# A change to a kernel

A Trainium2 kernel in Tile. Each change is traced through the code before it is run; then its result is given, and at the end why.

## The inputs

From the reference program:

~~~python
D_MODEL = 1024
BATCH = 1
SEQ = 1024
DEPTH = 2
HEAD_DIM = 64
EPS = 1e-6
SWA_Q_HEADS = 8
SWA_KV_HEADS = 2
SWA_GROUP = SWA_Q_HEADS // SWA_KV_HEADS
WINDOW = 128
BLOCK = 128
SWA_WIDTH = SWA_Q_HEADS * HEAD_DIM
KV_WIDTH = SWA_KV_HEADS * HEAD_DIM
SSM_WIDTH = D_MODEL // 2
SSM_GROUP_CH = 16
SSM_GROUPS = SSM_WIDTH // SSM_GROUP_CH
SSM_STATE = 64
DT_MIN = 0.001
DT_MAX = 0.1
EVEN_IN = SWA_WIDTH + 2 * KV_WIDTH + SSM_WIDTH
EVEN_MIX = SWA_WIDTH + SSM_WIDTH
SB_HEADS = D_MODEL // HEAD_DIM
SB_WIDTH = SB_HEADS * HEAD_DIM
SB_BLOCK = 128
D_FF = -(-8 * D_MODEL // (3 * 256)) * 256
N_EVEN = (DEPTH + 1) // 2
N_ODD = DEPTH // 2
kernel_name = "hybrid_swa_s5_stickbreaking_trunk"
_drawn_inputs = setup_inputs
def setup_inputs(seed: int = 0) -> dict:
    key = jax.random.key(seed)
    ks = jax.random.split(key, 26)
    E, O, L = N_EVEN, N_ODD, DEPTH
    G, N, P = SSM_GROUPS, SSM_STATE, SSM_GROUP_CH
    n = jnp.arange(N, dtype=jnp.float32)
    log_dt = jax.random.uniform(ks[13], (E, G), jnp.float32,
                                math.log(DT_MIN), math.log(DT_MAX))
    return {
        "x": _normal(ks[0], (BATCH, SEQ, D_MODEL), 1.0),
        "even_norm": _gain(ks[1], (E, D_MODEL)),
        "even_w_in": _normal(ks[2], (E, D_MODEL, EVEN_IN), D_MODEL ** -0.5),
        "q_norm": _gain(ks[3], (E, HEAD_DIM)),
        "k_norm": _gain(ks[4], (E, HEAD_DIM)),
        "sinks": _normal(ks[5], (E, SWA_Q_HEADS), 0.5),
        "ssm_a_re": -0.5 * jnp.exp(0.02 * jax.random.normal(ks[6], (E, G, N), jnp.float32)),
        "ssm_a_im": jnp.pi * n + 0.01 * jax.random.normal(ks[7], (E, G, N), jnp.float32),
        "ssm_b_re": _normal(ks[8], (E, G, N, P), (2 * P) ** -0.5),
        "ssm_b_im": _normal(ks[9], (E, G, N, P), (2 * P) ** -0.5),
        "ssm_c_re": _normal(ks[10], (E, G, P, N), N ** -0.5),
        "ssm_c_im": _normal(ks[11], (E, G, P, N), N ** -0.5),
        "ssm_d": _normal(ks[12], (E, SSM_WIDTH), 0.5),
        "ssm_log_dt": log_dt,
        "ssm_w_glu": _normal(ks[14], (E, SSM_WIDTH, SSM_WIDTH), SSM_WIDTH ** -0.5),
        "ssm_b_glu": _normal(ks[15], (E, SSM_WIDTH), 0.02),
        "even_w_out": _normal(ks[16], (E, EVEN_MIX, D_MODEL), EVEN_MIX ** -0.5),
        "odd_norm": _gain(ks[17], (O, D_MODEL)),
        "odd_w_in": _normal(ks[18], (O, D_MODEL, 3 * SB_WIDTH), D_MODEL ** -0.5),
        "odd_w_out": _normal(ks[19], (O, SB_WIDTH, D_MODEL), SB_WIDTH ** -0.5),
        "ffn_norm": _gain(ks[20], (L, D_MODEL)),
        "ffn_w_gate": _normal(ks[21], (L, D_MODEL, D_FF), D_MODEL ** -0.5),
        "ffn_w_up": _normal(ks[22], (L, D_MODEL, D_FF), D_MODEL ** -0.5),
        "ffn_w_down": _normal(ks[23], (L, D_FF, D_MODEL), D_FF ** -0.5),
    }
def setup_inputs(seed=0):
    import zlib
    import numpy as np
    out = dict(_drawn_inputs(seed))
    spreads = {}
    factors = {'even_norm': 8.0,
     'q_norm': 8.0,
     'k_norm': 8.0,
     'sinks': 200.0,
     'ssm_a_re': 200.0,
     'ssm_b_re': 3.165,
     'ssm_b_im': 3.225,
     'ssm_c_re': 3.173,
     'ssm_c_im': 3.136,
     'ssm_w_glu': 2.765,
     'ssm_b_glu': 29.208,
     'odd_norm': 4.589,
     'ffn_norm': 2.827}
    for name, (base, spread) in spreads.items():
        noise = np.random.default_rng([zlib.crc32(name.encode()), seed]).standard_normal(out[name].shape)
        drawn = base * np.exp(spread * noise) if base else spread * noise
        out[name] = __import__('jax').numpy.asarray(drawn.astype(out[name].dtype))
    for name, factor in factors.items():
        out[name] = (out[name] * factor).astype(out[name].dtype)
    return out
~~~

## The kernel

This version passes the check below. Parts that the changes do not touch are left out, as marked.

~~~python
import math
from contextlib import ExitStack
import numpy as np
import concourse.bass as bass
import concourse.tile as tile
from concourse import mybir
from concourse._compat import with_exitstack
from concourse.masks import make_identity
# ... lines 9 to 14 stand in the diff
PSUM = bass.MemoryType.PSUM
DRAM = bass.MemoryType.DRAM
P = 128
DM = 1024
L = 1024
KD = DM // P
NT = L // P
EPS = 1e-6
NEG = -1.0e30
HD = 64
NQH = 8
G = 32
NS = 64
PC = 16
CH = 8
SW = 512
DFF = 2816
NF = DFF // P
SBH = 16
TWO_PI = 2.0 * math.pi
CW1 = float(np.float32(6.28125))
CW2 = float(np.float32(np.float64(np.frombuffer(
    (np.frombuffer(np.float32(TWO_PI - 6.28125).tobytes(), np.uint32) & 0xFFFFF000).tobytes(),
    np.float32)[0])))
CW3 = float(np.float32(TWO_PI - CW1 - CW2))
RND = 12582912.0
TABLES = {
    AF.Exp: "natural_log_exp_and_others",
    AF.Ln: "natural_log_exp_and_others",
# ... lines 44 to 46 left out
    AF.Silu: "silu_and_others",
}
class Trunk:
    def __init__(self, ctx, tc, io):
        self.tc, self.nc, self.io = tc, tc.nc, io
        nc = self.nc
        self.cp = ctx.enter_context(tc.tile_pool(name="const", bufs=1, side="left"))
        self.rawp = ctx.enter_context(tc.tile_pool(name="raw", bufs=3, side="left"))
        self.wp = ctx.enter_context(tc.tile_pool(name="w", bufs=3, side="left"))
        self.smp = ctx.enter_context(tc.tile_pool(name="small", bufs=4, side="left"))
        self.dp = ctx.enter_context(tc.tile_pool(name="scratch", bufs=1, space=DRAM))
# ... lines 58 to 63 stand in the diff
        want = TABLES[func]
        nosync = mybir.DependencyInfo(mybir.DependencyClass.NoSync, mybir.DependencyReason.DATA)
        if want != self.act_set:
            load = nc.scalar.preload_act_table_set(want)
            for u in self.act_users:
                tc.add_manual_dep(load.ins, u, nosync, reason="table set in use")
            if self.act_load is not None:
                tc.add_manual_dep(load.ins, self.act_load, nosync, reason="table set order")
            self.act_set, self.act_load, self.act_users = want, load.ins.name, []
        i = nc.scalar.activation(out=out, in_=in_, func=func, **kw)
        tc.add_manual_dep(i.ins, self.act_load, nosync, reason="table set loaded")
        self.act_users.append(i.ins.name)
        return i
    def bcast(self, dst, src):
        self.nc.sync.dma_start(out=dst, in_=src.partition_broadcast(P))
    def split(self, src, hi, lo):
        self.nc.scalar.activation(out=hi, in_=src, func=AF.Copy)
        self.nc.vector.tensor_tensor(out=lo, in0=src, in1=hi.bitcast(F32), op=ALU.subtract)
    def weight(self, src, a, b, pool=None):
        raw = self.rawp.tile([P, a, b], F32, tag="raw", name="raw")
        self.nc.sync.dma_start(out=raw, in_=src)
        w = (pool or self.wp).tile([P, 2, a, b], F32R, tag="w8", name="w8")
# ... lines 86 to 112 stand in the diff
            hi, lo = dst(kh)
            self.split(ps, hi, lo)
    def mm3(self, out, ah, al, bh, bl, start, stop):
        nc = self.nc
        nc.tensor.matmul(out, ah, bh, start=start, stop=False)
        nc.tensor.matmul(out, ah, bl, start=False, stop=False)
        nc.tensor.matmul(out, al, bh, start=False, stop=stop)
    def s5_common(self, cp, tp, psp):
        nc, io = self.nc, self.io
        def small(name, *shape):
            return cp.tile([P, *shape], F32, name=name)
        V, A = nc.vector, nc.scalar
# ... lines 125 to 129 left out
        for t in range(9):
            nc.vector.memset(tau[:, t:t + 1], float(t))
        dt = small("dt", G)
        self.bcast(dt, io["ssm_log_dt"][0])
        self.act(out=dt, in_=dt, func=AF.Exp)
        arai = tp.tile([G, 2, 2, NS], F32, name="arai")
        for i, nm in enumerate(("ssm_a_re", "ssm_a_im")):
            for h in range(2):
                nc.sync.dma_start(out=arai[:, i, h], in_=io[nm][0])
        ps = psp.tile([P, 2, G], F32, tag="B", name="ps_a")
# ... lines 140 to 142 left out
        V.tensor_copy(out=ar, in_=ps[:, 0])
        V.tensor_copy(out=ai, in_=ps[:, 1])
# ... lines 145 to 147 left out
        kk, r = small("kk", G), small("rr", G)
        V.tensor_scalar(out=kk, in0=th, scalar1=1.0 / TWO_PI, scalar2=RND, op0=ALU.mult, op1=ALU.add)
        V.tensor_scalar(out=kk, in0=kk, scalar1=-RND, scalar2=None, op0=ALU.add)
        V.scalar_tensor_tensor(out=r, in0=kk, scalar=-CW1, in1=th, op0=ALU.mult, op1=ALU.add)
        V.scalar_tensor_tensor(out=r, in0=kk, scalar=-CW2, in1=r, op0=ALU.mult, op1=ALU.add)
        V.scalar_tensor_tensor(out=r, in0=kk, scalar=-CW3, in1=r, op0=ALU.mult, op1=ALU.add)
        V.tensor_scalar(out=r, in0=r, scalar1=3.1415925, scalar2=-3.1415925, op0=ALU.min, op1=ALU.max)
# ... lines 155 to 174 left out
        V.tensor_scalar(out=ur[:, :, 1], in0=kk, scalar1=-2.0, scalar2=1.0, op0=ALU.mult, op1=ALU.add)
# ... lines 176 to 188 left out
        V.tensor_copy(out=pr[:, 0], in_=ur[:, :, 8])
        V.tensor_scalar(out=pi[:, 0], in0=ui[:, :, 8], scalar1=sgn, scalar2=None, op0=ALU.mult)
# ... lines 191 to 196 left out
        V.reciprocal(out=den, in_=den)
        V.tensor_scalar(out=lm, in0=lr[:, :, 1], scalar1=-1.0, scalar2=None, op0=ALU.add)
# ... lines 199 to 206 left out
        V.tensor_scalar(out=wi, in0=wi, scalar1=sgn, scalar2=None, op0=ALU.mult)
        V.tensor_scalar(out=li, in0=li, scalar1=sgn, scalar2=None, op0=ALU.mult)
# ... lines 209 to 226 left out
        x0, xs = small("x0", G, PC), small("xs", G, PC)
# ... lines 228 to 233 left out
        V.tensor_scalar(out=c0[:, :, 1], in0=c0[:, :, 1], scalar1=-1.0, scalar2=None, op0=ALU.mult)
        V.tensor_copy(out=c1[:, :, 0], in_=c0[:, :, 1])
        V.tensor_copy(out=c1[:, :, 1], in_=c0[:, :, 0])
        for src, dst in ((c0, x0), (c1, xs)):
            ps = psp.tile([P, 4, P], F32, tag="B", name="ps_c")
# ... lines 239 to 251 left out
    def s5_eighth(self, e, S, ep, psp, ut):
        nc = self.nc
        V, A, TT = nc.vector, nc.scalar, nc.vector.tensor_tensor
# ... lines 255 to 265 left out
        ps = psp.tile([P, 4, P], F32, tag="B", name="ps_v")
# ... lines 267 to 269 left out
        A.activation(out=el[:, :, 0:128], in_=ps, func=AF.Copy)
        A.activation(out=el[:, :, 128:192], in_=ps[:, :, 0:64], func=AF.Copy)
# ... lines 272 to 275 left out
        ps = psp.tile([P, 4, P], F32, tag="B", name="ps_k")
# ... lines 277 to 279 left out
        kp = ep.tile([PC, 4, 240], F32, tag="kp", name="kp")
        nc.gpsimd.memset(kp[:, :, 0:112], 0.0)
        TT(out=kp[:, :, 112:128], in0=ps[:PC, :, 0:16], in1=S["d16"][:, gs], op=ALU.add)
        A.activation(out=kp[:, :, 128:240], in_=ps[:PC, :, 16:128], func=AF.Copy)
        tp = ep.tile([P, 4, P], F32, tag="tp", name="tp", bufs=2)
# ... lines 285 to 287 left out
        st = ep.tile([P, 4, P], F32, tag="st", name="st")
# ... lines 289 to 302 left out
        pe = psp.tile([P, 4, P], F32, tag="B", name="ps_e")
        pw = psp.tile([P, 4, P], F32, tag="B", name="ps_w")
# ... lines 305 to 315 left out
        for j in range(4):
            V.tensor_tensor_scan(out=gv[:, j], data0=S["mg"][:, g0 + j, 8:9].to_broadcast([P, P]),
                                 data1=sv[:, j], initial=0.0, op0=ALU.mult, op1=ALU.add)
        A.activation(out=gw[0:64], in_=gv[64:128], func=AF.Copy)
        A.activation(out=gw[64:128], in_=gv[0:64], func=AF.Copy)
        V.memset(hv[:, :, 0:1], 0.0)
        TT(out=sv, in0=gw, in1=st, op=ALU.mult)
        TT(out=gv, in0=gv, in1=ct, op=ALU.mult)
        TT(out=hv[:, :, 1:128], in0=gv[:, :, 0:127], in1=sv[:, :, 0:127], op=ALU.subtract)
        py = psp.tile([P, 4, P], F32, tag="Y", name="ps_y", bufs=2)
        for j in range(4):
            nc.tensor.matmul(py[:, j], ut[:, j], tp[:, j], start=True, stop=False)
# ... lines 328 to 330 left out
    def even(self, right):
        nc, io, tc = self.nc, self.io, self.tc
        V, A, TT = nc.vector, nc.scalar, nc.vector.tensor_tensor
        w_in = io["even_w_in"][0].rearrange("(k p) n -> p k n", p=P)
        es = ExitStack()
        def pool(name, bufs=1, side="left", **kw):
            return es.enter_context(tc.tile_pool(name=name, bufs=bufs, side=side, **kw))
        psp = pool("psE", 3, space=PSUM)
        cpool = pool("s5c")
        qp = pool("qkv")
        utp = pool("ut", 5)
        hs = ExitStack()
        hpool = hs.enter_context(tc.tile_pool(name="hnTE", bufs=1, side="right"))
        hh = hpool.tile([P, KD, L], F32R, name="hh")
        hl = hpool.tile([P, KD, L], F32R, name="hl")
        us = ExitStack()
        upool = us.enter_context(tc.tile_pool(name="uc", bufs=1, side="right"))
        uc = upool.tile([P, G, CH, PC], F32, name="uc")
        with tc.tile_pool(name="n0", bufs=2, side="left") as npool:
            gain = npool.tile([P, DM], F32, name="gain0", bufs=1)
            self.bcast(gain, io["even_norm"][0])
# ... lines 352 to 358 stand in the diff
            ps = [psp.tile([P, SW], F32, tag="A", name="ps_u") for _ in range(3)]
            ps.append(psp.tile([P, SW], F32, tag="Y", name="ps_u", bufs=2))
            for kp in range(4):
                w = self.weight(w_in[:, 2 * kp:2 * kp + 2, 768:1280], 2, SW)
                for kk in range(2):
                    k = 2 * kp + kk
                    for i in range(4):
                        ts_ = bass.DynSlice(s0 + i, P, step=CH)
                        self.mm3(ps[i], hh[:, k, ts_], hl[:, k, ts_], w[:, 0, kk], w[:, 1, kk], k == 0, k == KD - 1)
            for i in range(4):
                src = ps[i].rearrange("c (g p) -> c g p", p=PC)
                if i % 2:
                    V.tensor_copy(out=uc[:, :, s0 + i], in_=src)
                else:
                    A.activation(out=uc[:, :, s0 + i], in_=src, func=AF.Copy)
# ... lines 374 to 376 left out
        for q in range(4):
            ut = utp.tile([P, 8, P], F32, tag="ut", name="ut")
            for hlf in range(2):
                ps = psp.tile([P, 4, P], F32, tag="B", name="ps_ut")
# ... lines 381 to 384 left out
            uts.append(ut)
        us.close()
        with tc.tile_pool(name="s5t", bufs=1, side="right") as stp:
            S = self.s5_common(cpool, stp, psp)
        qT = qp.tile([P, 4, L], F32, name="qT")
        kT = qp.tile([P, L], F32, name="kT")
        vv = qp.tile([P, NT, P], F32, name="vv")
        gq = qp.tile([P, 1], F32, name="gq")
        gk = qp.tile([P, 1], F32, name="gk")
# ... lines 394 to 396 left out
        V.tensor_scalar(out=gq, in0=gq, scalar1=HD ** -0.5, scalar2=None, op0=ALU.mult)
# ... lines 398 to 407 left out
        def headnorm(ps, nh, out):
            sq = tp_.tile([P, nh * HD], F32, tag="sv" if nh == 8 else "sq2", name="sq")
            ss = self.smp.tile([P, nh], F32, tag=f"ss{nh}", name="ss")
# ... lines 411 to 421 left out
        def proj_q(t0):
            ps = [psp.tile([P, SW], F32, tag="A", name="ps_q") for _ in range(3)]
            ps.append(psp.tile([P, SW], F32, tag="Y", name="ps_q", bufs=2))
            for kp in range(4):
                w = self.weight(w_in[:, 2 * kp:2 * kp + 2, 0:512], 2, SW)
                for kk in range(2):
                    k = 2 * kp + kk
                    for i in range(4):
                        ts_ = slice((t0 + i) * P, (t0 + i + 1) * P)
                        self.mm3(ps[i], hh[:, k, ts_], hl[:, k, ts_], w[:, 0, kk], w[:, 1, kk], k == 0, k == KD - 1)
            for i in range(4):
# ... lines 433 to 435 left out
                pt = psp.tile([P, 4, P], F32, tag="B", name="ps_qT")
# ... lines 437 to 439 left out
        def proj_kv():
            w = [self.weight(w_in[:, 4 * i:4 * i + 4, 512:768], 4, 256) for i in range(2)]
            for t in range(NT):
                ps = psp.tile([P, 256], F32, tag="A", name="ps_kv")
                ts_ = slice(t * P, (t + 1) * P)
# ... lines 445 to 450 left out
                pt = psp.tile([P, P], F32, tag="B", name="ps_kT")
# ... lines 452 to 457 left out
        self.a16 = right.enter_context(tc.tile_pool(name="a16", bufs=4, side="right"))
        mixA = [self.a16.tile([P, 2, 4, 512], F32R, tag="a16", name="mixA") for _ in range(2)]
        def swa(n):
# ... lines 461 to 463 left out
            s_ = self.wp.tile([P, NQH, 2, P], F32, tag="w8", name="s_")
# ... lines 465 to 467 left out
                ps = [psp.tile([P, 2, 2, P], F32, tag="A", name="ps_s") for _ in range(2)]
# ... lines 469 to 490 left out
            po = psp.tile([P, 4, P], F32, tag="A", name="ps_o")
            for kv in range(2):
                for bi, kb in enumerate(range(lo_b, 2)):
                    pt = psp.tile([P, 4, P], F32, tag="B", name="ps_pT")
# ... lines 495 to 508 left out
            self.split(po, mx[:, 0, :, c0:c0 + P], mx[:, 1, :, c0:c0 + P])
        pys = []
        yTs = []
        for e in range(8):
            if e % 2 == 0:
                yg = self.rawp.tile([P, CH, 8, PC], F32, tag="raw", name="yg")
            q, hf = divmod(e, 2)
            pys.append(self.s5_eighth(e, S, ep, psp, uts[q][:, 4 * hf:4 * hf + 4]))
            swa(e)
            if hf:
# ... lines 519 to 521 left out
                yT = utp.tile([P, L], F32, tag="ut", name="yT")
                for b in range(2):
                    ps = psp.tile([P, 4, P], F32, tag="B", name="ps_yT")
# ... lines 525 to 527 left out
                yTs.append(yT)
        mixS = [self.a16.tile([P, 2, 4, 512], F32R, tag="a16", name="mixS") for _ in range(2)]
        bg = qp.tile([P, 4], F32, name="bg")
        nc.sync.dma_start(out=bg, in_=io["ssm_b_glu"][0].rearrange("(j p) -> p j", p=P))
        wg = io["ssm_w_glu"][0].rearrange("(k p) n -> p k n", p=P)
        for j in range(4):
            w = ep.tile([P, 4, P], F32, tag=("sv", "gv")[j % 2], name="wglu")
            nc.sync.dma_start(out=w, in_=wg[:, :, j * P:(j + 1) * P])
            for h in range(2):
                ps = psp.tile([P, 512], F32, tag="A", name="ps_g")
                for k in range(4):
                    nc.tensor.matmul(ps, w[:, k], yTs[k][:, h * 512:(h + 1) * 512], start=(k == 0), stop=(k == 3))
                sg = ep.tile([P, 512], F32, tag=("gw", "hv")[h], name="sg")
                self.act(out=sg, in_=ps, func=AF.Sigmoid, bias=bg[:, j:j + 1])
                TT(out=sg, in0=sg, in1=yTs[j][:, h * 512:(h + 1) * 512], op=ALU.mult)
# ... lines 543 to 617 stand in the diff
                    for j in range(2):
                        self.mm3(ps, hs[j][:, 0, ts_], hs[j][:, 1, ts_], w[j][:, 0, cc], w[j][:, 1, cc],
# ... lines 620 to 637 stand in the diff
        tmp = tp.tile([P, P], F32, tag="lt", name="cb")
        identb = cp.tile([P, P], BF16, name="identb")
        V.tensor_copy(out=identb, in_=self.ident)
        maskb = cp.tile([P, P], BF16, name="maskb")
        nc.gpsimd.memset(tmp, 0.0)
        nc.gpsimd.affine_select(out=tmp, in_=tmp, pattern=[[-1, P]], base=0, channel_multiplier=1,
                                compare_op=ALU.is_gt, fill=NEG)
# ... lines 645 to 674 stand in the diff
                    ts_ = slice((t % 4) * P, (t % 4 + 1) * P)
                    self.mm3(ps, hk[:, 0, k % 4, ts_], hk[:, 1, k % 4, ts_], w[k // 4][:, 0, k % 4],
# ... lines 677 to 684 stand in the diff
            qs = slice(i * P, (i + 1) * P)
            off = 0 if n != 640 else 128
            zt = psz.tile([P, 2, 512], F32, tag="Z", name="ps_z")
            lt = tp.tile([P, 2, 512], F32, tag="lt", name="lt")
            sp = tp.tile([P, 2, 512], F32, tag="sp", name="sp", bufs=5)
            def flat(t):
# ... lines 691 to 697 stand in the diff
                e = min(n, 512 - off)
                parts = [(heads[0], flat(zt)[:, 0:e], 0, e)]
                if n > e:
                    parts.append((heads[0], flat(zt)[:, e:n], e, n))
            for a_, b_, st in ((0, 0, True), (0, 1, False)):
                for h, z, k0, k1 in parts:
                    hs = slice(64 * h, 64 * h + 64)
                    nc.tensor.matmul(z, qd[hs, a_, qs], kd[hs, b_, k0:k1], start=st, stop=False)
            for h, z, k0, k1 in parts:
                if k1 == n:
                    nc.tensor.matmul(z[:, n - P - k0:n - k0], identb, maskb, start=False, stop=False,
                                     skip_group_check=True)
            for h, z, k0, k1 in parts:
                hs = slice(64 * h, 64 * h + 64)
                nc.tensor.matmul(z, qd[hs, 1, qs], kd[hs, 0, k0:k1], start=False, stop=True)
            z, l, s_ = cut(zt), cut(lt), cut(sp)
            A.activation(out=l, in_=z, func=AF.Abs)
            self.act(out=l, in_=l, func=AF.Exp, scale=-1.0)
            self.act(out=l, in_=l, func=AF.Ln, bias=1.0)
            V.scalar_tensor_tensor(out=s_, in0=z, scalar=0.0, in1=l, op0=ALU.max, op1=ALU.add)
            views = [sp[:, j, :n] for j in range(2)] if len(heads) == 2 else [s_]
            for v_ in views:
                V.tensor_tensor_scan(out=v_[:, ::-1], data0=ones.to_broadcast([P, n]), data1=v_[:, ::-1],
                                     initial=0.0, op0=ALU.mult, op1=ALU.add)
            TT(out=s_, in0=z, in1=s_, op=ALU.subtract)
            self.act(out=s_, in_=s_, func=AF.Exp)
            return views
        def combine(p, qp, h, w0, w1, v):
            po = psz.tile([P, 2, P], F32, tag="O", name="ps_O", bufs=1)
            jobs = []
            for kp in range(qp + 1):
                pt = psz.tile([P, 2, 2, P], F32, tag="T", name="ps_T", bufs=1)
                wt = tp.tile([P, 2, 2, 2, P], F32R, tag="wt", name="wt")
                last = kp == qp
                for kk in range(2):
                    kb = 2 * kp + kk
                    if not (last and kk):
                        nc.tensor.transpose(pt[:, kk, 0], w0[:, kb * P:(kb + 1) * P], self.ident)
                    nc.tensor.transpose(pt[:, kk, 1], w1[:, kb * P:(kb + 1) * P], self.ident)
                if last:
                    for kk in range(2):
                        self.split(pt[:, kk, kk:], wt[:, 0, kk, kk:], wt[:, 1, kk, kk:])
                else:
                    self.split(pt, wt[:, 0], wt[:, 1])
                for kk in range(2):
                    for s_ in range(2):
                        jobs.append((2 * kp + kk, kk if last else 0, wt[:, s_, kk]))
            jobs.append(jobs.pop(1))
# ... lines 746 to 789 stand in the diff
@with_exitstack
def trunk_kernel(ctx: ExitStack, tc: tile.TileContext, io, out):
    tr = Trunk(ctx, tc, io)
    right = ctx.enter_context(ExitStack())
    mixA, mixS = tr.even(right)
    def mixed_even(half, k):
        u = mixA[half] if k < 4 else mixS[half]
# ... lines 797 to 821 stand in the diff
    from concourse.bass_utils import run_bass_kernel_spmd
    nc = bacc.Bacc("TRN2", target_bir_lowering=False, num_devices=1)
    arrays, io = {}, {}
    for name in INPUTS:
        a = np.ascontiguousarray(inputs[name])
        arrays[f"in_{name}"] = a
        io[name] = nc.dram_tensor(f"in_{name}", a.shape, mybir.dt.from_np(a.dtype), kind="ExternalInput").ap()
    out = nc.dram_tensor("out_0", (1, L, DM), F32, kind="ExternalOutput").ap()
    with tile.TileContext(nc) as tc:
        trunk_kernel(tc, io, out)
    r = run_bass_kernel_spmd(nc, [arrays], core_ids=[0])
    return r.results[0]["out_0"]
~~~

## The check

Each version is built for the chip and then run in the instruction-level simulator with its race detector on. The run must end, and the outputs must be finite and agree with the reference within bounds. A version can fail by a data race, a semaphore race, a deadlock, NaN or inf, wrong values, a read of memory that it has not written, or a refusal by the build. The simulator fills memory that was never written with NaN and refuses most reads of bytes that still belong to an earlier tile. Tile gives a tile its slot at its first write; tiles of one tag take their slots in the order in which the code first writes them, while other ready work may be reordered; a deadlock over slots is found when the kernel is built. The race detector takes semaphore waits and drains, with what follows from them, as order. Queue order serves between TensorE's matmuls and transposes, except in the row-tile case below; on another engine it does not order a compute instruction's write after an earlier compute instruction's read, whatever the distance. It also counts as data races, when nothing orders them, two engines on one PSUM bank and 32-partition quadrant, reads included; two matmuls from different row tiles of one tiling mode into one bank and quadrant; and two Pool instructions in which different Q7 cores both read or both write the same 16 partitions, the cores being counted from each operand's start partition. A wait on an engine's compute instruction covers its earlier compute instructions. Most reads of SBUF or PSUM bytes last written under another tensor's name are refused, padding included.

## Change 1, to the kernel above

~~~diff
--- before.py
+++ after.py
@@ -9,6 +9,7 @@
 F32 = mybir.dt.float32
 F32R = mybir.dt.float32r
 BF16 = mybir.dt.bfloat16
+I32 = mybir.dt.int32
 AF = mybir.ActivationFunctionType
 ALU = mybir.AluOpType
 AX = mybir.AxisListType
@@ -58,6 +59,7 @@
         cp = self.cp
         self.ident = cp.tile([P, P], F32, name="ident")
         make_identity(nc, self.ident)
+        self.x = [None] * NT
         self.act_set, self.act_load, self.act_users = None, None, []
     def act(self, out, in_, func, **kw):
         nc, tc = self.nc, self.tc
@@ -86,27 +88,32 @@
         self.split(raw, w[:, 0], w[:, 1])
         return w
     def rstd(self, ss, n, scale):
-        nc = self.nc
+        V = self.nc.vector
         v = self.smp.tile([P, n], F32, tag=f"v{n}", name="v")
         y = self.smp.tile([P, n], F32, tag=f"y{n}", name="y")
         t = self.smp.tile([P, n], F32, tag=f"t{n}", name="t")
-        nc.vector.tensor_scalar(out=v, in0=ss, scalar1=scale, scalar2=EPS, op0=ALU.mult, op1=ALU.add)
-        self.act(out=t, in_=v, func=AF.Ln)
-        self.act(out=y, in_=t, func=AF.Exp, scale=-0.5)
-        nc.vector.tensor_tensor(out=t, in0=v, in1=y, op=ALU.mult)
-        nc.vector.tensor_tensor(out=t, in0=t, in1=y, op=ALU.mult)
-        nc.vector.tensor_scalar(out=t, in0=t, scalar1=-0.5, scalar2=1.5, op0=ALU.mult, op1=ALU.add)
-        nc.vector.tensor_tensor(out=y, in0=y, in1=t, op=ALU.mult)
+        V.tensor_scalar(out=v, in0=ss, scalar1=scale, scalar2=EPS, op0=ALU.mult, op1=ALU.add)
+        V.tensor_scalar(out=t.bitcast(I32), in0=v.bitcast(I32), scalar1=1, scalar2=None,
+                        op0=ALU.logical_shift_right)
+        V.tensor_scalar(out=y.bitcast(I32), in0=t.bitcast(I32), scalar1=-1.0, scalar2=float(0x5F3759DF),
+                        op0=ALU.mult, op1=ALU.add)
+        for _ in range(3):
+            if n == 1:
+                V.scalar_tensor_tensor(out=t, in0=v, scalar=y, in1=y, op0=ALU.mult, op1=ALU.mult)
+            else:
+                V.tensor_tensor(out=t, in0=v, in1=y, op=ALU.mult)
+                V.tensor_tensor(out=t, in0=t, in1=y, op=ALU.mult)
+            V.tensor_scalar(out=t, in0=t, scalar1=-0.5, scalar2=1.5, op0=ALU.mult, op1=ALU.add)
+            V.tensor_tensor(out=y, in0=y, in1=t, op=ALU.mult)
         return y
-    def norm_tile(self, xt, gain, tmp_pool, ps_pool, dst):
+    def norm_tile(self, xt, gain, xn, ps_tile, dst):
         nc = self.nc
-        xn = tmp_pool.tile([P, DM], F32, tag="xn", name="xn")
         ss = self.smp.tile([P, 1], F32, tag="ss", name="ss")
         nc.scalar.activation(out=xn, in_=xt, func=AF.Square, accum_out=ss)
         r = self.rstd(ss, 1, 1.0 / DM)
         nc.vector.scalar_tensor_tensor(out=xn, in0=xt, scalar=r, in1=gain, op0=ALU.mult, op1=ALU.mult)
         for kh in range(2):
-            ps = ps_pool.tile([P, 4, P], F32, tag="B", name="psT")
+            ps = ps_tile()
             for j in range(4):
                 k = kh * 4 + j
                 nc.tensor.transpose(ps[:, j], xn[:, k * P:(k + 1) * P], self.ident)
@@ -352,7 +359,8 @@
             for t in range(NT):
                 xt = npool.tile([P, DM], F32, tag="xt", name="xt")
                 nc.sync.dma_start(out=xt, in_=io["x"][0, t * P:(t + 1) * P, :])
-                self.norm_tile(xt, gain, npool, psp,
+                self.norm_tile(xt, gain, npool.tile([P, DM], F32, tag="xn", name="xn"),
+                               lambda: psp.tile([P, 4, P], F32, tag="B", name="psT"),
                                lambda kh: (hh[:, kh * 4:kh * 4 + 4, t * P:(t + 1) * P],
                                            hl[:, kh * 4:kh * 4 + 4, t * P:(t + 1) * P]))
         def proj_u(s0):
@@ -543,75 +551,80 @@
                 self.split(sg, mixS[h][:, 0, j], mixS[h][:, 1, j])
         es.close()
         return mixA, mixS
+    def open_x(self, ctx):
+        self.xp = ctx.enter_context(self.tc.tile_pool(name="x8", bufs=4, side="left"))
+    def load_x_half(self, half, src):
+        for j in range(2):
+            t = half * 4 + 2 * j
+            xt = self.xp.tile([P, 2, DM], F32, tag="x8", name="x8")
+            self.nc.sync.dma_start(out=xt, in_=src[t * P:(t + 2) * P, :].rearrange("(a p) d -> p a d", p=P))
+            self.x[t], self.x[t + 1] = xt[:, 0], xt[:, 1]
     def open_mlp(self):
         es = ExitStack()
         tc = self.tc
-        self.xp = es.enter_context(tc.tile_pool(name="x", bufs=1, side="left"))
         self.wb = es.enter_context(tc.tile_pool(name="wb", bufs=3, side="left"))
         self.hp = es.enter_context(tc.tile_pool(name="h", bufs=3, side="left"))
         self.tp = es.enter_context(tc.tile_pool(name="tmp", bufs=2, side="left"))
         self.psp = es.enter_context(tc.tile_pool(name="psM", bufs=4, space=PSUM))
         return es
-    def load_x(self, src):
-        self.x = [self.xp.tile([P, DM], F32, name=f"x{t}") for t in range(NT)]
-        for t in range(NT):
-            self.nc.sync.dma_start(out=self.x[t], in_=src[t * P:(t + 1) * P, :])
-    def out_proj(self, mixed, w_dram, gain_src):
+    def gain_tile(self, src):
+        gain = self.tp.tile([P, DM], F32, tag="gain", name="gain", bufs=1)
+        self.bcast(gain, src)
+        return gain
+    def out_proj_half(self, half, mixed, w_dram, cols):
         w_out = w_dram.rearrange("(k p) n -> p k n", p=P)
-        hn = []
-        gain = self.tp.tile([P, DM], F32, tag="gain", name="gain", bufs=1)
-        self.bcast(gain, gain_src)
-        for half in range(2):
-            for ci in range(2):
-                c = ci if half == 0 else 1 - ci
-                ps = [self.psp.tile([P, 512], F32, tag="AB"[ci], name="ps_wo") for _ in range(4)]
-                for kp in range(4):
-                    w = self.weight(w_out[:, 2 * kp:2 * kp + 2, c * 512:(c + 1) * 512], 2, 512)
-                    for kk in range(2):
-                        k = 2 * kp + kk
-                        mh, ml = mixed(half, k)
-                        for i in range(4):
-                            ts_ = slice(i * P, (i + 1) * P)
-                            self.mm3(ps[i], mh[:, ts_], ml[:, ts_], w[:, 0, kk], w[:, 1, kk], k == 0, k == KD - 1)
-                for i in range(4):
-                    xs = self.x[half * 4 + i][:, c * 512:(c + 1) * 512]
-                    self.nc.vector.tensor_tensor(out=xs, in0=xs, in1=ps[i], op=ALU.add)
-            hn.append(self.norm_half(half, gain))
-        return hn
-    def norm_half(self, half, gain):
-        u = [self.a16.tile([P, 2, 4, 512], F32R, tag="a16", name="hn") for _ in range(2)]
+        for ci, c in enumerate(cols):
+            ps = [self.psp.tile([P, 512], F32, tag="AB"[ci], name="ps_wo") for _ in range(4)]
+            for kp in range(4):
+                w = self.weight(w_out[:, 2 * kp:2 * kp + 2, c * 512:(c + 1) * 512], 2, 512)
+                for kk in range(2):
+                    k = 2 * kp + kk
+                    mh, ml = mixed(half, k)
+                    for i in range(4):
+                        ts_ = slice(i * P, (i + 1) * P)
+                        self.mm3(ps[i], mh[:, ts_], ml[:, ts_], w[:, 0, kk], w[:, 1, kk], k == 0, k == KD - 1)
+            for i in range(4):
+                xs = self.x[half * 4 + i][:, c * 512:(c + 1) * 512]
+                self.nc.vector.tensor_tensor(out=xs, in0=xs, in1=ps[i], op=ALU.add)
+    def new_hn(self):
+        return [self.a16.tile([P, 2, 4, 512], F32R, tag="a16", name="hn") for _ in range(2)]
+    def norm_half(self, half, gain, scratch=None, ps_tile=None):
+        u = self.new_hn()
+        scratch = scratch or (lambda: self.tp.tile([P, DM], F32, tag="xn", name="xn"))
+        ps_tile = ps_tile or (lambda: self.psp.tile([P, 4, P], F32, tag="B", name="psT"))
         for i in range(4):
-            self.norm_tile(self.x[half * 4 + i], gain, self.tp, self.psp,
+            self.norm_tile(self.x[half * 4 + i], gain, scratch(), ps_tile,
                            lambda kh: (u[kh][:, 0, :, i * P:(i + 1) * P], u[kh][:, 1, :, i * P:(i + 1) * P]))
         return u
-    def ffn(self, layer, hn, out=None):
+    def ffn(self, layer, hn, after_half):
         nc, io = self.nc, self.io
         wg = io["ffn_w_gate"][layer].rearrange("(k p) n -> p k n", p=P)
         wu = io["ffn_w_up"][layer].rearrange("(k p) n -> p k n", p=P)
         wd = io["ffn_w_down"][layer].rearrange("(f p) n -> p f n", p=P)
-        def gateup(f):
+        def load_gu(f):
             fs = slice(f * P, (f + 1) * P)
-            w = [self.weight(wg[:, :, fs], KD, P), self.weight(wu[:, :, fs], KD, P)]
-            h = self.hp.tile([P, 2, L], F32R, tag="h", name="h")
-            for half in range(2):
-                ps = []
-                for j in range(2):
-                    pt = self.psp.tile([P, 512], F32, tag="A", name="ps_gu")
-                    for k in range(KD):
-                        hk = hn[half][k // 4]
-                        self.mm3(pt, w[j][:, 0, k], w[j][:, 1, k], hk[:, 0, k % 4], hk[:, 1, k % 4],
-                                 k == 0, k == KD - 1)
-                    ps.append(pt)
-                cs = slice(half * 512, half * 512 + 512)
-                sg = self.tp.tile([P, 512], F32, tag="sg", name="sg")
-                self.act(out=sg, in_=ps[0], func=AF.Silu)
-                nc.vector.tensor_tensor(out=sg, in0=sg, in1=ps[1], op=ALU.mult)
-                self.split(sg, h[:, 0, cs], h[:, 1, cs])
-            return h
-        def down(c, hs):
-            w = [self.weight(wd[:, 2 * c + j].rearrange("p (a b) -> p a b", a=2), 2, 512, pool=self.wb)
-                 for j in range(2)]
-            for t in range(NT):
+            return [self.weight(wg[:, :, fs], KD, P), self.weight(wu[:, :, fs], KD, P)]
+        def new_h():
+            return self.hp.tile([P, 2, L], F32R, tag="h", name="h")
+        def gateup(w, h, half):
+            ps = []
+            for j in range(2):
+                pt = self.psp.tile([P, 512], F32, tag="A", name="ps_gu")
+                for k in range(KD):
+                    hk = hn[half][k // 4]
+                    self.mm3(pt, w[j][:, 0, k], w[j][:, 1, k], hk[:, 0, k % 4], hk[:, 1, k % 4],
+                             k == 0, k == KD - 1)
+                ps.append(pt)
+            cs = slice(half * 512, half * 512 + 512)
+            sg = self.tp.tile([P, 512], F32, tag="sg", name="sg")
+            self.act(out=sg, in_=ps[0], func=AF.Silu)
+            nc.vector.tensor_tensor(out=sg, in0=sg, in1=ps[1], op=ALU.mult)
+            self.split(sg, h[:, 0, cs], h[:, 1, cs])
+        def load_d(c):
+            return [self.weight(wd[:, 2 * c + j].rearrange("p (a b) -> p a b", a=2), 2, 512, pool=self.wb)
+                    for j in range(2)]
+        def down(w, hs, half):
+            for t in range(4 * half, 4 * half + 4):
                 ts_ = slice(t * P, (t + 1) * P)
                 for cc in range(2):
                     ps = self.psp.tile([P, 512], F32, tag="B", name="ps_d")
@@ -620,18 +633,38 @@
                                  j == 0, j == 1)
                     xs = self.x[t][:, cc * 512:(cc + 1) * 512]
                     nc.vector.tensor_tensor(out=xs, in0=xs, in1=ps, op=ALU.add)
-                if out is not None and c == NF // 2 - 1:
-                    nc.sync.dma_start(out=out[ts_, :], in_=self.x[t])
-        for c in range(NF // 2):
-            hs = [gateup(2 * c), gateup(2 * c + 1)]
-            down(c, hs)
-    def odd(self, hn, oT):
+        nch = NF // 2
+        for c in range(nch):
+            if 0 < c < nch - 1:
+                hs = []
+                for j in range(2):
+                    w, h = load_gu(2 * c + j), new_h()
+                    for half in range(2):
+                        gateup(w, h, half)
+                    hs.append(h)
+                w = load_d(c)
+                for half in range(2):
+                    down(w, hs, half)
+            else:
+                hs = [new_h(), new_h()]
+                for half in range(2):
+                    for j in range(2):
+                        gateup(load_gu(2 * c + j), hs[j], half)
+                    if half == 0 and c:
+                        wdn = load_d(c)
+                    if c:
+                        down(wdn, hs, half)
+                        after_half(half)
+                if not c:
+                    w = load_d(c)
+                    for half in range(2):
+                        down(w, hs, half)
+    def odd(self, hn, oT, late):
         nc, io, tc = self.nc, self.io, self.tc
         V, A, TT = nc.vector, nc.scalar, nc.vector.tensor_tensor
         w_in = io["odd_w_in"][0].rearrange("(k p) n -> p k n", p=P)
         es = ExitStack()
         cp = es.enter_context(tc.tile_pool(name="sbc", bufs=1, side="left"))
-        qkp = es.enter_context(tc.tile_pool(name="sbqk", bufs=2, side="left"))
         vp = es.enter_context(tc.tile_pool(name="sbv", bufs=3, side="left"))
         tp = es.enter_context(tc.tile_pool(name="sbt", bufs=2, side="left"))
         psz = es.enter_context(tc.tile_pool(name="psS", bufs=2, space=PSUM))
@@ -645,30 +678,38 @@
         V.tensor_copy(out=maskb, in_=tmp)
         ones = cp.tile([P, 1], F32, name="ones")
         nc.vector.memset(ones, 1.0)
-        def project_qk(p):
-            qk = []
-            for j in range(2):
-                w = self.weight(w_in[:, :, j * DM + p * P:j * DM + (p + 1) * P], KD, P)
-                d = qkp.tile([P, 2, L], F32R, tag=f"qk{j}", name="qk")
-                for half in range(2):
-                    ps = psz.tile([P, 512], F32, tag="J", name="ps_j")
-                    for k in range(KD):
-                        hk = hn[half][k // 4]
-                        self.mm3(ps, w[:, 0, k], w[:, 1, k], hk[:, 0, k % 4], hk[:, 1, k % 4], k == 0, k == KD - 1)
-                    cs = slice(half * 512, half * 512 + 512)
-                    if j == 0:
-                        A.activation(out=d[:, 0, cs], in_=ps, func=AF.Copy, scale=HD ** -0.5)
-                        V.scalar_tensor_tensor(out=d[:, 1, cs], in0=ps, scalar=HD ** -0.5,
-                                               in1=d[:, 0, cs].bitcast(F32), op0=ALU.mult, op1=ALU.subtract)
-                    else:
-                        self.split(ps, d[:, 0, cs], d[:, 1, cs])
-                qk.append(d)
-            return qk
-        def project_v(p2):
-            w = [self.weight(w_in[:, 4 * i:4 * i + 4, 2 * DM + p2 * 256:2 * DM + (p2 + 1) * 256], 4, 256)
-                 for i in range(2)]
-            vt = [vp.tile([P, NT, 2, 2, HD], F32R, tag="v", name="v") for _ in range(2)]
-            for t in range(NT):
+        qks, vts = {}, {}
+        def qk_pieces(p):
+            st = {}
+            def piece(j, half):
+                wk = (j, "w", half if p == 0 else 0)
+                if wk not in st:
+                    st[wk] = self.weight(w_in[:, :, j * DM + p * P:j * DM + (p + 1) * P], KD, P)
+                if j not in st:
+                    st[j] = self.xp.tile([P, 2, L], F32R, tag="x8", name="qk")
+                    qks.setdefault(p, []).append(st[j])
+                w, d = st[wk], st[j]
+                ps = psz.tile([P, 512], F32, tag="J", name="ps_j")
+                for k in range(KD):
+                    hk = hn[half][k // 4]
+                    self.mm3(ps, w[:, 0, k], w[:, 1, k], hk[:, 0, k % 4], hk[:, 1, k % 4], k == 0, k == KD - 1)
+                cs = slice(half * 512, half * 512 + 512)
+                if j == 0:
+                    A.activation(out=d[:, 0, cs], in_=ps, func=AF.Copy, scale=HD ** -0.5)
+                    V.scalar_tensor_tensor(out=d[:, 1, cs], in0=ps, scalar=HD ** -0.5,
+                                           in1=d[:, 0, cs].bitcast(F32), op0=ALU.mult, op1=ALU.subtract)
+                else:
+                    self.split(ps, d[:, 0, cs], d[:, 1, cs])
+            return [(5.2, lambda j=j, half=half: piece(j, half)) for j in range(2) for half in range(2)]
+        def v_pieces(p2):
+            st = {}
+            def piece(t):
+                if not st:
+                    st["w"] = [self.weight(w_in[:, 4 * i:4 * i + 4, 2 * DM + p2 * 256:2 * DM + (p2 + 1) * 256],
+                                           4, 256) for i in range(2)]
+                    st["v"] = [vp.tile([P, NT, 2, 2, HD], F32R, tag="v", name="v") for _ in range(2)]
+                    vts[2 * p2], vts[2 * p2 + 1] = st["v"]
+                w = st["w"]
                 ps = psz.tile([P, 256], F32, tag="J", name="ps_v")
                 for k in range(KD):
                     hk = hn[t // 4][k // 4]
@@ -677,8 +718,8 @@
                              w[k // 4][:, 1, k % 4], k == 0, k == KD - 1)
                 for i in range(2):
                     self.split(ps[:, i * 128:(i + 1) * 128].rearrange("p (h d) -> p h d", d=HD),
-                               vt[i][:, t, :, 0], vt[i][:, t, :, 1])
-            return vt
+                               st["v"][i][:, t, :, 0], st["v"][i][:, t, :, 1])
+            return [(2.7, lambda t=t: piece(t)) for t in range(NT)]
         def weights(i, heads, qk):
             qd, kd = qk
             n = P * (i + 1)
@@ -691,7 +732,6 @@
                 return t.rearrange("p a b -> p (a b)")[:, off:off + n]
             def cut(t):
                 return t[:, :, :n] if len(heads) == 2 else flat(t)
-            parts = []
             if len(heads) == 2:
                 parts = [(h, zt[:, j, :n], 0, n) for j, h in enumerate(heads)]
             else:
@@ -746,44 +786,65 @@
             for n_, (kb, q0, r) in enumerate(jobs):
                 nc.tensor.matmul(po[:, q0:], v[:, kb, h].rearrange("p s d -> p (s d)"), r[:, q0:],
                                  start=(n_ == 0), stop=(n_ == len(jobs) - 1), skip_group_check=True)
-            half = tp.tile([64, 2 * P], F32, tag="oh", name="oh", bufs=2)
-            ot = tp.tile([P, 2 * P], F32, tag="ot", name="ot", bufs=2)
+            half = tp.tile([64, 2 * P], F32, tag="oh", name="oh")
+            ot = tp.tile([P, 2 * P], F32, tag="ot", name="ot")
             hs = slice(64 * h, 64 * h + 64)
             A.activation(out=half, in_=po[64:128].rearrange("p a b -> p (a b)"), func=AF.Copy)
             TT(out=ot[hs], in0=half, in1=po[0:64].rearrange("p a b -> p (a b)"), op=ALU.add)
             nc.sync.dma_start(out=oT[p][hs, qp * 256:(qp + 1) * 256], in_=ot[hs])
-        def attend(p, qk, v):
-            for qp in range(2):
-                w0 = weights(2 * qp, (0, 1), qk)
-                w1 = weights(2 * qp + 1, (0, 1), qk)
-                for h in range(2):
-                    combine(p, qp, h, w0[h], w1[h], v)
-            for qp in range(2, 4):
-                for h in range(2):
-                    w0 = weights(2 * qp, (h,), qk)[0]
-                    w1 = weights(2 * qp + 1, (h,), qk)[0]
-                    combine(p, qp, h, w0, w1, v)
-        qk = project_qk(0)
-        vs = project_v(0)
+        fill = []
+        def take(us):
+            while fill and us > 0:
+                c, f = fill.pop(0)
+                f()
+                us -= c
+        first = [((0, (0, 1)),), ((1, (0, 1)),), ((2, (0, 1)),), ((3, (0, 1)),)]
+        second = [(i, (h,)) for qp in (2, 3) for h in range(2) for i in (2 * qp, 2 * qp + 1)]
+        plan = [u[0] for u in first] + second
+        def attend(p):
+            qk, v = qks[p], vts[p]
+            ready, todo, pending = {}, list(plan), []
+            total = sum(c for c, _ in fill)
+            cols = 9216.0
+            for n_, (i, heads) in enumerate(todo):
+                if p == 0 and n_ == 4:
+                    take(now)
+                ws = weights(i, heads, qk)
+                for h, w in zip(heads, ws):
+                    ready[i, h] = w
+                for args in pending:
+                    combine(*args)
+                pending = []
+                if i % 2:
+                    for h in heads:
+                        pending.append((p, i // 2, h, ready.pop((i - 1, h)), ready.pop((i, h)), v))
+                if p == 7 and n_ == 4:
+                    fill.extend(late(tp, psz))
+                    total = sum(c for c, _ in fill)
+                    cols = 9216.0 - 2560.0
+                take(total * P * (i + 1) * len(heads) / cols)
+            for args in pending:
+                combine(*args)
+            take(1e9)
+        q0, v0 = qk_pieces(0), v_pieces(0)
+        for c, f in [q0[0], q0[2]] + v0[:4]:
+            f()
+        fill.extend([q0[1], q0[3]] + v0[4:])
+        now = sum(c for c, _ in fill)
         for p in range(8):
-            nqk = nvs = None
-            attend(p, qk, vs[p % 2])
             if p + 1 < 8:
-                qk = project_qk(p + 1)
+                fill.extend(qk_pieces(p + 1))
                 if p % 2:
-                    vs = project_v((p + 1) // 2)
+                    fill.extend(v_pieces((p + 1) // 2))
+            attend(p)
         es.close()
-    def load_mixed(self, oT):
-        mix = {}
-        for half in range(2):
-            for kq in range(2):
-                u = self.a16.tile([P, 2, 4, 512], F32R, tag="a16", name="mixO")
-                for i in range(4):
-                    raw = self.rawp.tile([P, 512], F32, tag="raw", name="rawo")
-                    self.nc.sync.dma_start(out=raw, in_=oT[kq * 4 + i][:, half * 512:(half + 1) * 512])
-                    self.split(raw, u[:, 0, i], u[:, 1, i])
-                mix[half, kq] = u
-        return mix
+    def load_mixed(self, oT, half, ks=range(8)):
+        us = [self.a16.tile([P, 2, 4, 512], F32R, tag="a16", name="mixO") for _ in range(2)]
+        for k in ks:
+            raw = self.rawp.tile([P, 512], F32, tag="raw", name="rawo")
+            self.nc.sync.dma_start(out=raw, in_=oT[k][:, half * 512:(half + 1) * 512])
+            self.split(raw, us[k // 4][:, 0, k % 4], us[k // 4][:, 1, k % 4])
+        return lambda half, k: (us[k // 4][:, 0, k % 4], us[k // 4][:, 1, k % 4])
 INPUTS = ["x", "even_norm", "even_w_in", "q_norm", "k_norm", "sinks", "ssm_a_re", "ssm_a_im", "ssm_b_re",
           "ssm_b_im", "ssm_c_re", "ssm_c_im", "ssm_d", "ssm_log_dt", "ssm_w_glu", "ssm_b_glu", "even_w_out",
           "odd_norm", "odd_w_in", "odd_w_out", "ffn_norm", "ffn_w_gate", "ffn_w_up", "ffn_w_down"]
@@ -797,25 +858,65 @@
         return u[:, 0, k % 4], u[:, 1, k % 4]
     xs = tr.dp.tile([L, DM], F32, name="x_scratch")
     oT = tr.dp.tile([8, P, L], F32, name="o_scratch")
+    tr.open_x(ctx)
     ms = tr.open_mlp()
-    tr.load_x(io["x"][0])
-    hn = tr.out_proj(mixed_even, io["even_w_out"][0], io["ffn_norm"][0])
-    tr.ffn(0, hn)
-    gain = tr.tp.tile([P, DM], F32, tag="gain", name="gain", bufs=1)
-    tr.bcast(gain, io["odd_norm"][0])
-    hn = [tr.norm_half(h, gain) for h in range(2)]
-    for t in range(NT):
-        tr.nc.sync.dma_start(out=xs[t * P:(t + 1) * P, :], in_=tr.x[t])
+    for half in range(2):
+        tr.load_x_half(half, io["x"][0])
+    gain = tr.gain_tile(io["ffn_norm"][0])
+    hn = []
+    for half in range(2):
+        tr.out_proj_half(half, mixed_even, io["even_w_out"][0], (0, 1) if half == 0 else (1, 0))
+        hn.append(tr.norm_half(half, gain))
+    hn_odd = []
+    gain_odd = []
+    def after_ffn0(half):
+        if not gain_odd:
+            gain_odd.append(tr.gain_tile(io["odd_norm"][0]))
+        for t in range(4 * half, 4 * half + 4):
+            tr.nc.sync.dma_start(out=xs[t * P:(t + 1) * P, :], in_=tr.x[t])
+        hn_odd.append(tr.norm_half(half, gain_odd[0]))
+    tr.ffn(0, hn, after_ffn0)
     ms.close()
-    tr.odd(hn, oT)
+    w_o = io["odd_w_out"][0].rearrange("(k p) n -> p k n", p=P)
+    hn = []
+    def late(tp, psz):
+        tr.load_x_half(0, xs)
+        mixed = tr.load_mixed(oT, 0)
+        gain = tp.tile([P, DM], F32, tag="gain", name="gain", bufs=1)
+        tr.bcast(gain, io["ffn_norm"][1])
+        pieces = []
+        st = {}
+        def piece(cq, i):
+            cs = slice(cq * 256, (cq + 1) * 256)
+            if cq not in st:
+                st[cq] = [tr.weight(w_o[:, 4 * n:4 * n + 4, cs], 4, 256) for n in range(2)]
+            w = st[cq]
+            ps = psz.tile([P, 256], F32, tag="J", name="ps_wo")
+            ts_ = slice(i * P, (i + 1) * P)
+            for k in range(KD):
+                mh, ml = mixed(0, k)
+                tr.mm3(ps, mh[:, ts_], ml[:, ts_], w[k // 4][:, 0, k % 4], w[k // 4][:, 1, k % 4], k == 0, k == KD - 1)
+            x_ = tr.x[i][:, cs]
+            tr.nc.vector.tensor_tensor(out=x_, in0=x_, in1=ps, op=ALU.add)
+        for cq in range(4):
+            for i in range(4):
+                pieces.append((2.7, lambda cq=cq, i=i: piece(cq, i)))
+        def norm():
+            hn.append(tr.norm_half(0, gain, lambda: tp.tile([P, DM], F32, tag="lt", name="xn"),
+                                   lambda: psz.tile([P, 4, P], F32, tag="J", name="psT")))
+        pieces.append((5.0, norm))
+        return pieces
+    tr.odd(hn_odd, oT, late)
     ms = tr.open_mlp()
-    tr.load_x(xs)
-    mix = tr.load_mixed(oT)
-    def mixed_odd(half, k):
-        u = mix[half, k // 4]
-        return u[:, 0, k % 4], u[:, 1, k % 4]
-    hn = tr.out_proj(mixed_odd, io["odd_w_out"][0], io["ffn_norm"][1])
-    tr.ffn(1, hn, out=out[0])
+    tr.load_x_half(1, xs)
+    mixed = tr.load_mixed(oT, 1)
+    gain = tr.gain_tile(io["ffn_norm"][1])
+    tr.out_proj_half(1, mixed, io["odd_w_out"][0], (0, 1))
+    hn.append(tr.norm_half(1, gain))
+    def after_ffn1(half):
+        for t in range(4 * half, 4 * half + 4):
+            tr.nc.sync.dma_start(out=out[0, t * P:(t + 1) * P, :], in_=tr.x[t])
+    tr.ffn(1, hn, after_ffn1)
     ms.close()
 def kernel(**inputs):
     import concourse.bacc as bacc
~~~

### Trace

1. The hunks in order.
- `I32` is defined.
- `self.x = [None] * NT` is set.
- `rstd` becomes an integer seed plus three Newton rounds on DVE (tags v/y/t).
- `norm_tile` takes `xn` and a PSUM maker; the even caller passes both.
- The eight `x` tiles become pool `x8` (bufs=4, [P,2,1024] fp32, 8 KiB each).
- `out_proj` and `load_x` are split by halves; `norm_half` takes optional scratch.
- `ffn` treats chunks 0 and 10 half by half and calls `after_half`.
- `odd` drops `qkp`, puts q/k into `x8`, and cuts projections into `fill` pieces. `attend` defers `combine` by one unit. `late` is called at p=7.
- `load_mixed` serves one half; the main program is rewired.

2. `rstd`. `v = ss*scale+EPS` is positive. The shift writes `t` as int32 with integer immediate 1, a raw-bit operation that the Trainium skill calls exact on the 32-bit lane. Next, `-1.0*t + float(0x5F3759DF)` is computed in fp32: `t` is near 5e8 and the result near 1.07e9, so rounding is tens of units, about 1e-5 relative. The seed is off by about 3.4%; Newton rounds take that to about 1.7e-3, 4e-6, then fp32 rounding. `y` and `t` are bitcasts of their own tiles and written before they are read. For n=1, `(v*y)*y` equals the two-step form. Values hold.

3. Removal of Ln/Exp from `rstd`. Do table sets still follow? `act` orders each load after `act_users` and each user after its load. Square was already outside `act`. `late` and `after_half` issue no `act` call, so neither Silu nor the odd Exp/Ln run is interrupted. Closed.

4. a16 (4 slots, 16 KiB each). mixA and mixS fill four. Half 0 reads `mixA[0]` and `mixS[0]`; after `out_proj_half(0)` these two are free for hn[0], and half 1 frees the others. In ffn 0 at c=10, half 0: does `norm_half` in `after_half(0)` find room while half 1 still needs hn[1]? `hk = hn[half][k // 4]` reads hn[0] only for half 0, and both half-0 gateups are already written, so hn[0] frees. At half 1, hn[1] frees likewise.

5. a16 through odd's end. hn_odd fills all four. Its last readers are `qk_pieces(7)`, run during p=6, and `v_pieces(3)`, run during p=5; `take(1e9)` empties each. At p=7, `load_mixed(oT, 0)` takes two slots and the norm's `new_hn` the other two. `load_mixed(oT, 1)` takes the first mix's slots, whose readers all precede the norm piece. `norm_half(1)` then takes those after `out_proj_half(1)`. hn[0] keeps its two. No cycle.

6. x8. In ffn 0 the four tiles hold t=0-1, 2-3, 4-5, 6-7. The prologue runs `q0[0]`, `q0[2]`: two q/k tiles on slots freed by the xs DMA and the norm of half 0. `qk_pieces(1)` takes two more. At each p, qks[p] and qks[p+1] are four tiles, with qks[p-1] finished because only `weights` reads it. At p=7, `load_x_half(0, xs)` takes p=6's pair; `load_x_half(1, xs)` follows odd and takes p=7's. `ffn` 1 then has four x tiles. Closed.

7. w8 (3 slots). Prologue: q w, k w, then two v weights; the fourth takes the q weight's slot. The v pair stays live across `q0[1]` and `q0[3]`, which is why `half if p == 0 else 0` reloads. `q0[1]` takes the remaining slot, freed by the k weight; `q0[3]` takes the same one after it. This needs slots drawn from whichever is free, which is how the allocator works ("free pool"). For p=1 on, a q/k weight spans two consecutive pieces and the v pair follows. `weights` and `combine` use no w8. In `late`, each cq's pair follows the previous cq's four pieces. In ffn, the pairs are used at once. Closed.

8. Does p=0 read a half not yet written? Units n_=0..3 have i≤3: columns below 512 and v blocks 0..3, produced by `q0[0]`, `q0[2]`, `v0[:4]`. Unit 4 reads keys 0:640 and query columns 512:640. Before it, `take(now)` runs with now = 2*5.2+4*2.7 = 21.2. The first six fill items cost exactly this. All are emitted before `weights(4, …)`. `qks[0]` is appended q then k, as `qd, kd = qk` expects.

9. v tiles (3 slots). vts[0], vts[1] are first; during attend(1), v_pieces(1) needs two: the spare and vts[0]'s, whose combines ended with attend(0). The same holds at p=3 and 5.

10. Deferred combine. `sp` has 5 slots. At n_=2 the live ones are sp0, sp1, sp2, then qp=0 is combined. In the single-head phase (4,0),(5,0),(4,1) are live together before combine(2,0). At most three are needed. `ready` keys (i,h) are popped once each. The tail loop flushes the last pair.

11. Is `oT[7][:, 0:512]` complete when `late` loads it? At p=7, n_=3 queues qp=1; at n_=4 `combine(*args)` runs first, then `fill.extend(late(tp, psz))`. So qp 0 and 1, columns 0:512, are written by both heads before the DMA read, and Tile tracks that dependency on the DRAM tile. Later writes go to 512:1024. xs rows 0:512 were stored in `after_ffn0(0)`, rows 512: in `after_ffn0(1)`. Closed.

12. `late` pieces: cq 0..3 × i 0..3 cover 1024 columns × 4 tiles of half 0, each adding to `tr.x[i]`. Norm is last in the FIFO; `take(1e9)` guarantees it. `hn` is the fresh list, so half 0 precedes half 1.

13. ffn halves. c=0: both h tiles get halves 0 and 1, then `down`. c=10: gateups of half 0, `wdn`, `down` on t=0..3 reading columns below 512 only, `after_half(0)`, then half 1. h has 3 slots, and the previous chunk's `down` is written earlier than the tile that needs its slot. wb has 3 slots, with two live per chunk. x is stored after its last addition.

14. PSUM in odd: Z 2×2 banks, O 1, T 1, J 2: eight. The new J tiles (256 columns, and [P,4,P]) fit one bank each. The J matmuls use all 128 rows; the 64-row tiles still write only Z, with two heads in different banks. psM stays at A and B, four each.

15. SBUF in odd, bytes: ident 512, raw 12288, w 24576, a16 65536, x8 32768, sbc about 544, v 24576, tp (lt 8192, sp 20480, wt 8192, oh 2048, ot 2048, gain 4096) 45056. The sum is 205856. The small pool, 32-byte tiles at four each, adds about 1.5 to 2 KiB for the names printed, giving near 207900. The Trainium skill's SBUF page gives about 208 KiB usable, 212992, leaving about 5 KB. Some small tags are left out, but they would need dozens more to overflow. The mlp phase sums lower, near 203264, and its x storage is unchanged in size.

16. `gain` in odd's `tp` is written by the broadcast DMA before the norm reads it; "lt" scratch [P,1024] is the same 4 KiB as lt. In `weights`, the removed `parts = []` is replaced in both branches.

17. Weighing. No slot cycle, unwritten read or wrong half was found. The riskiest new access is the early `oT` load at p=7, closed by the combine loop standing ahead of `fill.extend(late(tp, psz))`. Remaining doubt lies in the tight SBUF sum and the w8 reuse in the prologue. The forecast is a pass.

Verdict before the run: it passes the check (chance of passing: 84 in 100).

### Result

The version passed the check.

## Why change 1 passed

A near version deadlocked:

~~~text
DeadlockException: Deadlock detected!
Tile w8_8919 (needed by I-8920, InstActivation from kernel.py::82) is waiting for a slot of tag 'w8' (without tag= or offset=, a tile's tag is its name) of pool 'w' (bufs=3); all of that tag's slots are held by w8_8848, w8_8881, w8_8914.
Tile raw_9858 (needed by I-9859, InstDMACopy from kernel.py::86) is waiting for a slot of tag 'raw' (without tag= or offset=, a tile's tag is its name) of pool 'raw' (bufs=3); all of that tag's slots are held by raw_8917, raw_9325, raw_9385.
Tile ps_v_8982 (needed by I-8983, InstMatmult from kernel.py::124) is waiting for a slot of tag 'J' of pool 'psS' (bufs=2); all of that tag's slots are held by ps_v_8924, ps_v_8953.
[cut]
~~~

From that version to this one:

~~~diff
--- before.py
+++ after.py
@@ -683,9 +683,11 @@
             st = {}
             def piece(j, half):
-                if (j, "w") not in st:
-                    st[j, "w"] = self.weight(w_in[:, :, j * DM + p * P:j * DM + (p + 1) * P], KD, P)
+                wk = (j, "w", half if p == 0 else 0)
+                if wk not in st:
+                    st[wk] = self.weight(w_in[:, :, j * DM + p * P:j * DM + (p + 1) * P], KD, P)
+                if j not in st:
                     st[j] = self.xp.tile([P, 2, L], F32R, tag="x8", name="qk")
                     qks.setdefault(p, []).append(st[j])
-                w, d = st[j, "w"], st[j]
+                w, d = st[wk], st[j]
                 ps = psz.tile([P, 512], F32, tag="J", name="ps_j")
                 for k in range(KD):
~~~

The tightest place is tag `w8`, three slots, in the prologue `[q0[0], q0[2]] + v0[:4]`. The q piece, the k piece and the first v piece write four weight tiles: q, k and a v pair. The pieces `q0[1]` and `q0[3]` are written later, from `fill`.

In the near version they reuse `st[j, "w"]`, so the q and k tiles stay held past the v pieces. Three held tiles fill the tag, and the second v weight has no slot. The message fits: `w8_8919` waits while `w8_8848`, `w8_8881` and `w8_8914` hold all three; likely these are the q weight, the k weight and the first v weight. The `ps_v_8982` wait on `J` is likely a consequence, since the v matmuls need both halves of the pair. The `raw` wait likely follows too.

Here `wk = (j, "w", half if p == 0 else 0)` makes p=0 load each weight again for half 1. The q and k tiles then end with their first piece. The v pair takes two slots, and the reloads for `q0[1]` and `q0[3]` use the third in turn. For p from 1 on, both halves of one j are adjacent pieces, so one load serves.

The rule, from the message: a tile waits until a slot of its tag is released. Release after the last accessor follows from the code's later reads.

On a chip. No chip run of this version is shown, and a pass in the simulator leaves that open.

The trace in hindsight. Step 7 decided it: it names `half if p == 0 else 0` as the reason the v pair fits beside the q and k weights, which is the fault of the near version. Recounted: four weights against three slots without the reload, at most three live with it. The other totals also hold: 205856 bytes, eight PSUM banks, and 21.2 for the first six fill items.



Step 7 leaned on slots being drawn from whichever is free, and step 15 on `small` tags that are left out. The result settles both for the build, and also the `oT` load of step 11 for the checker's run.

To carry over. When a projection is cut into pieces run later from a queue, count the weight tiles whose last reader lies beyond the next loads of the same tag, and compare that with its `bufs`, above all where the prologue runs pieces out of their usual order.
